# Modulated mixer layers, attention and mLSTM block, then top-two expert routing

A Trainium2 kernel in Tile, and a series of changes to it. Each change is traced through the code, then its result is given.

The kernel runs two modulated layers over input and context, then a block with rotary attention and mLSTM heads, and ends in a grouped mixture of experts with a final norm. Large weights stream through `raw_load`, which walks a list of pool slots, and most linear layers use a three-product float32r split on the tensor engine. After routing, `gather` selects up to 32 tokens per expert with one-hot matmuls, and each of eight trips over `q` computes four experts while, on all but the last trip, the next group's inputs are already being gathered. `scatter_matrix` builds the matrix whose matmuls return weighted results into `res`, and `overflow` handles experts with more than `CAP` tokens. Dependencies between engines are tracked from program order, and each tag's buffer count limits how many of its tiles are alive together.

## The kernel

This version passes the check below. Parts that the changes do not touch are left out, as marked.

~~~python
from contextlib import ExitStack
from itertools import chain
import concourse.bass as bass
import concourse.tile as tile
from concourse import mybir
from concourse.bass import ds
from concourse._compat import with_exitstack
F32 = mybir.dt.float32
F32R = mybir.dt.float32r
I32 = mybir.dt.int32
AF = mybir.ActivationFunctionType
OP = mybir.AluOpType
AX = mybir.AxisListType
PSUM = bass.MemoryType.PSUM
D = 1024
KD = 8
FF = 22
FBLK = ((0, 8), (8, 7), (15, 7))
EPS = 1e-6
DEPTH = 2
CAP = 32
FILL = ((1, 1, 1, 1, 1, 1, 1), (0, 0, 0, 1, 0, 1, 1))
LATE = (2, 2)
EARLY, LAST, HP2 = 6, 6, 8
SIDE = ((12, 1.7), (3, 0.6))
RATIO = (2.5, 4)
TWO_PI = (6.28125, 0.0019350051879882812, 3.019916050561733e-07)
INV_2PI = 0.15915494309189535
HALF_PI = 1.5707963267948966
PI_IN = 3.1415925
MAGIC = 12582912.0
COLS = {}
_n = 0
for _name, _w in (
# ... lines 35 to 39 left out
    + [(f"pool_scale{l}", 2) for l in range(DEPTH)]
    + [("b_ada2", 48), ("norm1_g", 8), ("norm2_g", 8), ("norm_f_g", 8), ("conv_w", 32), ("conv_b", 8),
       ("attn_g", 4), ("mlstm_g", 4), ("b_gate", 1), ("invf", 1), ("sign", 1)]
):
    COLS[_name] = (_n, _w)
    _n += _w
NCOLS = _n
@with_exitstack
def network(ctx: ExitStack, tc: tile.TileContext, a, out, dbg=None):
    nc = tc.nc
    PE, ACT, DVE, POOL = nc.tensor, nc.scalar, nc.vector, nc.gpsimd
    cst = ctx.enter_context(tc.tile_pool(name="cst", bufs=1))
    rawp = ctx.enter_context(tc.tile_pool(name="rawp", bufs=6))
    psum = ctx.enter_context(tc.tile_pool(name="psum", bufs=1, space=PSUM))
    def load(name, shape, dtype=F32):
        t = cst.tile(shape, dtype, name=name + "_sb", tag=name)
        nc.sync.dma_start(t, a[name])
        return t
# ... lines 58 to 61 left out
    res = cst.tile([128, KD, 256], F32, name="res")
    def r_(k, s):
        return (res if s == 0 else resc)[:, k]
    onescol = cst.tile([128, 1], F32, name="onescol")
    POOL.memset(onescol, 1.0)
    mhalf = cst.tile([128, 16], F32, name="mhalf")
    POOL.memset(mhalf, -0.5)
    def col(name, i=0, n=None):
        o, w = COLS[name]
        return cols[:, o + i:o + i + (n or 1)]
    def colv(name):
        o, w = COLS[name]
        return cols[:, o:o + w]
    raws, turn = [(rawp, "raw")] * 6, [0]
    def more_raw(name, n):
        p = ctx.enter_context(tc.tile_pool(name=name, bufs=n, reuse_waits="tile"))
        t = turn[0] % len(raws)
        raws[:] = raws[t:] + raws[:t] + [(p, "raw")] * n
        turn[0] = 0
    def raw_load(src, n):
        pool, tag = raws[turn[0] % len(raws)]
        turn[0] += 1
        t = pool.tile([128, 2048], F32, name="raw", tag=tag)
        nc.sync.dma_start(t[:, :n], src)
        return t
    def psmm():
        return psum.tile([128, 512], F32, name="mm", tag="mm", bufs=3)
    def pstp():
        return psum.tile([128, 512], F32, name="tp", tag="tp", bufs=2)
    ACT.activation(silu_c, silu_c, AF.Silu)
    mod = [cst.tile([128, 48, 2], F32, name=f"mod{i}") for i in range(3)]
    POOL.memset(mod[2], 0.0)
    def ada(i, j, pool):
        finish(ada_steps(i, j, pool))
    def ada_steps(i, j, pool):
        ps = psum.tile([128, 512], F32, name="ada", tag="ada")
# ... lines 98 to 104 left out
        r = pool.tile([128, 512], F32, name="adar", tag="adar", bufs=1)
# ... lines 106 to 113 left out
    def ada_dve_steps(i, j, pool):
        nv = 2 if i < 2 else 1
        accs = [pool.tile([128, 512], F32, name=f"dv{c}", tag=f"dv{c}", bufs=1) for c in range(nv)]
        for u in range(2):
            w = raw_load(a["w_ada"][i, j, u], 2048)
            for g in range(4):
                for c, ac in enumerate(accs):
                    sc, ws = silu_c[:, 0 if i < 2 else 1, 4 * u + g, c:c + 1], w[:, 512 * g:512 * g + 512]
                    if u + g == 0:
                        DVE.tensor_scalar(ac, ws, sc, None, op0=OP.mult)
                    else:
                        DVE.scalar_tensor_tensor(ac, ws, sc, ac, op0=OP.mult, op1=OP.add)
                yield
        for c, ac in enumerate(accs):
            pt = pstp()
            for q in range(4):
                PE.transpose(pt[:, 128 * q:128 * q + 128], ac[:, 128 * q:128 * q + 128], ident)
            v = mod[i][:, 4 * j:4 * j + 4, c]
            DVE.reduce_sum(out=v, in_=pt.rearrange("p (q t) -> p q t", q=4), axis=AX.X)
            DVE.tensor_tensor(out=v, in0=v, in1=col(f"b_ada{i}", 4 * j, 4), op=OP.add)
    def scale_half(t, i, sec, gname, h):
        s = slice(4 * h, 4 * h + 4)
        DVE.scalar_tensor_tensor(t[:, s], mod[i][:, 8 * sec + 4 * h:8 * sec + 4 * h + 4, :], 1.0,
                                 colv(gname)[:, s, None].to_broadcast([128, 4, 2]), op0=OP.add, op1=OP.mult)
    def scale_cols(i, sec, gname):
        t = cst.tile([128, KD, 2], F32, name=f"A{i}_{sec}")
        for h in range(2):
            scale_half(t, i, sec, gname, h)
        return t
    def split(p, raw, n):
        wh = p.wp.tile([128, 1024], F32R, name="wh", tag="wh")
        wl = p.wp.tile([128, 1024], F32R, name="wl", tag="wl")
        ACT.activation(wh[:, :n], raw, AF.Copy)
        p.count += 1
        eng = POOL if p.share and p.count % p.share == 0 else DVE
        eng.tensor_tensor(out=wl[:, :n], in0=raw, in1=wh[:, :n], op=OP.subtract)
        return wh, wl
    def linear_steps(p, raw, kc, hh, hl, n, first=0, every=2):
        wh, wl = split(p, raw, kc * 128)
        ps = psmm()
        for kk in range(kc):
            k = (kk + first) % kc
            s = slice(128 * k, 128 * k + 128)
            for i, (w, h) in enumerate(((wh, hh), (wh, hl), (wl, hh))):
                PE.matmul(ps[:, :n], w[:, s], h[k][:, :n],
                          start=kk == 0 and i == 0, stop=kk == kc - 1 and i == 2)
            if kk % every == every - 1 and kk < kc - 1:
                yield
        return ps
    def finish(steps):
        while True:
            try:
                next(steps)
            except StopIteration as e:
                return e.value
    def linear(*a, **k):
        return finish(linear_steps(*a, **k))
    def rstd(p, acc, n):
        nt = n // 128
        pt = pstp()
        for c in range(nt):
            PE.matmul(pt[:, c:c + 1], acc[:, 128 * c:128 * c + 128], onescol, start=True, stop=True)
        ms = p.wk.tile([128, 4], F32, name="ms")
        DVE.tensor_scalar(ms[:, :nt], pt[:, :nt], 1.0 / D, EPS, op0=OP.mult, op1=OP.add)
        rs = p.wk.tile([128, 4], F32, name="rs")
        POOL.tensor_tensor(out=rs[:, :nt], in0=ms[:, :nt], in1=mhalf[:, :nt], op=OP.pow)
        return rs
    def rstd_bc(p, acc, n):
        rs = rstd(p, acc, n)
        return rows(rs, n // 128)
    def rows(rs, nt):
        bc = pstp()
        for c in range(nt):
            PE.transpose(bc[:, 128 * c:128 * c + 128], rs[:, c:c + 1].to_broadcast([128, 128]), ident)
        return bc
    def sq_acc(p, acc, k, parts):
        c = slice(256 * parts[0], 256 * parts[-1] + 256)
        sq = acc if k == 0 else p.wk.tile([128, p.n], F32, name="sq", tag="sq", bufs=p.sq)
        for s in parts:
            ACT.activation(sq[:, 256 * s:256 * s + 256], r_(k, s), AF.Square)
        if k:
            DVE.tensor_tensor(out=acc[:, c], in0=acc[:, c], in1=sq[:, c], op=OP.add)
    def new_acc(p):
        return p.wk.tile([128, p.n], F32, name="acc", tag="acc", bufs=1)
    def htiles(p):
        return (p.hp.tile([128, p.n], F32R, name="hh", tag="hh"), p.hp.tile([128, p.n], F32R, name="hl", tag="hl"))
    def modulated(p, acc, n, A, i, sec, mid=None):
        bc = rstd_bc(p, acc, n)
        hh, hl = [], []
        for k in range(KD):
            if k == 4 and mid:
                mid()
            t = p.wk.tile([128, p.n], F32, name="t", tag="t")
# ... lines 207 to 216 left out
    def split_act(p, src, n, scale=None, dst=None):
        h1, h2 = dst or htiles(p)
        if scale is None:
            ACT.activation(h1[:, :n], src, AF.Copy)
            DVE.tensor_tensor(out=h2[:, :n], in0=src, in1=h1[:, :n], op=OP.subtract)
        else:
            ACT.activation(h1[:, :n], src, AF.Copy, scale=scale)
            DVE.scalar_tensor_tensor(h2[:, :n], src, scale, h1[:, :n], op0=OP.mult, op1=OP.subtract)
        return h1, h2
    rope2 = cst.tile([128, 2, 256], F32, name="rope2")
    acc2 = rope2[:, 1]
    def rope_tables(wk):
        ang = wk.tile([128, 2, 256], F32, name="ang", tag="p")
        kf = wk.tile([128, 256], F32, name="kf", tag="p")
# ... lines 231 to 247 left out
    def fill(p, n):
        for _ in range(n):
            if todo:
                ada(*todo.pop(0), p.wk)
    class Pools:
        share = count = 0
        sq = 2
    with ExitStack() as b1:
        hp = b1.enter_context(tc.tile_pool(name="hp", bufs=8))
        ap_ = b1.enter_context(tc.tile_pool(name="actp", bufs=20))
        wp = b1.enter_context(tc.tile_pool(name="wp", bufs=3))
        wk = b1.enter_context(tc.tile_pool(name="wk", bufs=2))
        c1 = b1.enter_context(tc.tile_pool(name="c1", bufs=1))
        resc = c1.tile([128, KD, 256], F32, name="resc")
        def load1(name, shape, src=None):
            t = c1.tile(shape, F32, name=name + "_sb", tag=name)
            nc.sync.dma_start(t, a[name] if src is None else src)
            return t
        P1 = Pools()
        P1.hp, P1.wp, P1.wk, P1.n = hp, wp, wk, 512
        nc.sync.dma_start(res, a["xT"])
        nc.sync.dma_start(resc, a["ctxT"])
        acc = new_acc(P1)
        for s in range(2):
            for k in range(KD):
                sq_acc(P1, acc, k, (s,))
        fill(P1, 2)
        A1 = cst.tile([128, KD, 2], F32, name="A0_1")
        scale_half(A1, 0, 1, "g_mix0", 0)
        first = []
        def second():
            first.append(raw_load(a["w_in"][0, 0], 2048))
            fill(P1, 2)
            scale_half(A1, 0, 1, "g_mix0", 1)
        hh, hl = modulated(P1, acc, 512, A1, 0, 0, second)
        for l in range(DEPTH):
            n = 512 if l == 0 else 256
            ns = n // 256
            if l:
                hh, hl = modulated(P1, acc, 512, scale_cols(l, 1, f"g_mix{l}"), l, 0)
                fill(P1, 2)
            if dbg is not None and f"h{l}" in dbg:
                for k in range(KD):
                    nc.sync.dma_start(dbg[f"h{l}"][:, k], hh[k].bitcast(F32))
            held = [None]
            def project(i):
                if i % 2 == 0:
                    held[0] = first.pop() if first else raw_load(a["w_in"][l, i // 2], 2048)
                o = 1024 * (i % 2)
                return linear_steps(P1, held[0][:, o:o + 1024], KD, hh, hl, 512 if i < 2 else n)
            def head_norm(ps, m, gain):
                t = ap_.tile([128, 512], F32, name="qt", tag="a")
                sq = wk.tile([128, 512], F32, name="sq")
# ... lines 301 to 306 left out
                st = wk.tile([128, 2, 8], F32, name="st")
# ... lines 308 to 310 left out
            def head_norm2(t, st, m, gain, key=False):
                mc = m // 128
                stw = wk.tile([128, 4, 128], F32, name="stw", tag="sq")
# ... lines 314 to 320 left out
                sw = wk.tile([128, 256], F32, name="sw")
# ... lines 322 to 326 left out
            def stacked(t, m, key):
                S = [ap_.tile([128, 512], F32R, name=f"S{b}", tag="a") for b in range(2)]
                low = ap_.tile([128, 512], F32R, name="low", tag="a") if key else None
# ... lines 330 to 339 left out
            if l == 0:
# ... lines 341 to 344 left out
                upad = c1.tile([128, 2, 2, 272], F32, name="upad")
                POOL.memset(upad, 0.0)
            ps = finish(project(1))
            vT = ap_.tile([128, 512], F32, name="vT", tag="a")
# ... lines 349 to 352 left out
            vtok = ap_.tile([128, 512], F32, name="vtok", tag="a")
# ... lines 354 to 359 left out
            def softmax(p, sc, nt, nk):
                mx = wk.tile([128, 4, 2], F32, name="mx", bufs=4)
# ... lines 362 to 373 left out
            def score(o, i, b, qc, kc):
                q, r = qT[i][0][b], slice(64 * b, 64 * b + 64)
                PE.matmul(o, q[:, qc], kS[b][:, kc], start=True, stop=False)
                PE.matmul(o, q[r, qc], klow[r, kc], start=False, stop=True)
            def scores():
                return psum.tile([128, 512], F32, name="sc", tag="sc", bufs=2)
            def attend(i, s, b, t):
                sc = psum.tile([128, 512], F32, name="sc", tag="sc", bufs=2)
# ... lines 382 to 387 left out
                p = wk.tile([128, 512], F32, name="p")
# ... lines 389 to 391 left out
            def weigh(p, i, s, b, t):
                pt = pstp()
                if s == 0:
                    if t == 0:
                        PT[b] = [ap_.tile([128, 2, 256], F32, name="pT", tag="a") for _ in range(2)]
# ... lines 397 to 401 left out
                else:
                    PT[b] = [ap_.tile([128, 2, 256], F32, name="pT", tag="a")]
# ... lines 404 to 418 left out
                if s == ns - 1:
                    dst = [ap_.tile([128, 512], F32R, name="ma", tag="a") for _ in range(2)]
# ... lines 421 to 434 left out
            def pooling(z):
                U = upad[:, z]
                d = wk.tile([128, 2, 256], F32, name="pd", tag="t")
                for s in range(ns):
                    w = wk.tile([128, 2, 272], F32, name="pw", bufs=1)
# ... lines 440 to 451 left out
            def fourier(z):
                ab = [ap_.tile([128, 2, 256], F32, name="ab", tag="a") for _ in range(ns)]
# ... lines 454 to 467 left out
                ft = wk.tile([128, 512], F32, name="t")
# ... lines 469 to 473 left out
            def other():
                def modulation(step):
                    for _ in range(FILL[l][step]):
                        yield from ada_steps(*todo.pop(0), P1.wk)
                        yield
# ... lines 479 to 496 left out
                for i in range(8, 10):
                    ps = yield from project(i)
                    uf[i - 8] = t = ap_.tile([128, 512], F32, name="uf", tag="a")
# ... lines 500 to 533 left out
            def tick():
                nonlocal credit
                credit += SIDE[l][1]
                while credit >= 1:
                    credit -= 1
                    next(side, None)
# ... lines 540 to 542 left out
            for bi, (f0, fn) in enumerate(FBLK):
                ah, al = [], []
                for f in range(f0, f0 + fn):
# ... lines 546 to 548 left out
                    sg = wk.tile([128, 512], F32, name="sg", tag="t")
# ... lines 550 to 552 left out
                    h1 = ap_.tile([128, 512], F32R, name="ah", tag="a")
                    h2 = ap_.tile([128, 512], F32R, name="al", tag="a")
                    ACT.activation(h1[:, :n], sg[:, :n], AF.Copy)
                    DVE.tensor_tensor(out=h2[:, :n], in0=sg[:, :n], in1=h1[:, :n], op=OP.subtract)
                    ah.append(h1)
                    al.append(h2)
                    tick()
                for u in range(4):
                    w = fn * 128
                    raw = raw_load(a[f"w_dn{bi}"][l, u], 2 * w)
                    for e in range(2):
# ... lines 564 to 566 left out
                        for s in range(ns):
                            c = slice(256 * s, 256 * s + 256)
                            DVE.scalar_tensor_tensor(r_(k, s), ps[:, c], mod[l][:, 40 + k, s:s + 1], r_(k, s),
                                                     op0=OP.mult, op1=OP.add)
                        if bi == len(FBLK) - 1 and l == 0:
                            sq_acc(P1, acc, k, (0, 1))
            list(side)
    A1 = scale_cols(2, 1, "norm1_g")
    more_raw("rawp2", EARLY)
    tokp = ctx.enter_context(tc.tile_pool(name="tokp", bufs=1))
    lg = tokp.tile([128, 2, 36], F32, name="lg")
    rs2 = tokp.tile([128, 2], F32, name="rs2")
    big = ctx.enter_context(tc.tile_pool(name="big", bufs=1))
    def eight(i, name):
        return big.tile([128, 2048], F32, name=name, tag=f"big{i}")
    with ExitStack() as b2:
        P2 = Pools()
        P2.hp = b2.enter_context(tc.tile_pool(name="hp2", bufs=HP2))
        P2.wp = b2.enter_context(tc.tile_pool(name="wp2", bufs=3))
        P2.wk = wk = b2.enter_context(tc.tile_pool(name="wk2", bufs=2))
        P2.n, P2.share = 256, 3
        c2 = b2.enter_context(tc.tile_pool(name="c2", bufs=1))
        qk_m = eight(0, "qk_m").rearrange("p (c t) -> p c t", t=256)
        vn = eight(1, "vn")
        v_m = vn[:, 0:1024].rearrange("p (t c) -> p t c", t=2)
        nraw = vn[:, 1024:2048].rearrange("p (c t) -> p c t", t=256)
        qk_a = eight(2, "qk_a").rearrange("p (c t) -> p c t", t=256)
        va = eight(3, "va")
        v_a = va[:, 0:1024].rearrange("p (t c) -> p t c", t=2)
        araw = va[:, 1024:2048].rearrange("p (c t) -> p c t", t=256)
        def load2(name, shape, src=None):
            t = c2.tile(shape, F32, name=name + "_sb", tag=name)
            nc.sync.dma_start(t, a[name] if src is None else src)
            return t
        acc = new_acc(P2)
# ... lines 602 to 630 left out
        s8 = c2.tile([128, 4, 8], F32, name="s8")
# ... lines 632 to 640 left out
        mc = c2.tile([128, 5, 4], F32, name="mcols")
        DVE.tensor_copy(mc, pc[:, 0:20].rearrange("p (a b) -> p a b", b=4))
        def pair(u):
            raw = raw_load(a["w_in2"][u], 2048)
            for e in range(2):
                yield 2 * u + e, linear(P2, raw[:, 1024 * e:1024 * e + 1024], KD, hh, hl, 256)
# ... lines 647 to 664 left out
        def conv(u):
            for i, ps in pair(u):
                up = wk.tile([128, 260], F32, name="up", tag="sq")
# ... lines 668 to 670 left out
                t = wk.tile([128, 256], F32, name="cv", tag="t")
# ... lines 672 to 675 left out
        def roped(u):
            for i, ps in pair(u):
                t = qk_a[:, i - 8]
                ACT.activation(t, ps[:, 0:256], AF.Copy)
                sw = wk.tile([128, 256], F32, name="sw")
                DVE.stream_shuffle(sw, t, [(x + 16) % 32 for x in range(32)])
                DVE.tensor_tensor(out=sw, in0=sw, in1=rope2[:, 1], op=OP.mult)
                DVE.tensor_tensor(out=t, in0=t, in1=rope2[:, 0], op=OP.mult)
                DVE.tensor_tensor(out=t, in0=t, in1=sw, op=OP.add)
        def gates_o(u):
            for i, ps in pair(u):
                ACT.activation(o_m[:, i - 16], ps[:, 0:256], AF.Tanh, scale=0.5)
                DVE.tensor_scalar(o_m[:, i - 16], o_m[:, i - 16], 0.5, 0.5, op0=OP.mult, op1=OP.add)
        em = c2.tile([128, 2, 4], F32, name="em")
        sds = [None] * 4
        ACT.activation(em, mc[:, 3:5], AF.Exp, scale=-1.0)
        def mlstm_scores(h):
            pb = pstp()
            PE.matmul(pb[:, 0:256], ident[0:4, h:h + 1].to_broadcast([4, 128]), Mt, start=True, stop=True)
            dm = wk.tile([128, 384], F32, name="dm", tag="p")
# ... lines 696 to 699 left out
            ps = psum.tile([128, 512], F32, name="sc", tag="sc", bufs=2)
            PE.matmul(ps[:, 0:256], qk_m[:, 4 + h, c0], qk_m[:, h], start=True, stop=True)
            PE.matmul(ps[:, 256:384], qk_m[:, 4 + h, c1_], qk_m[:, h, c1_], start=True, stop=True)
            sds[h] = sd = wk.tile([128, 384], F32, name="sd", tag="p0")
            DVE.scalar_tensor_tensor(sd, ps[:, 0:384], 128.0 ** -0.5, dm, op0=OP.mult, op1=OP.mult)
        def mlstm_sums(h):
            sd = sds[h]
            pn = psum.tile([128, 512], F32, name="ada", tag="ada")
# ... lines 708 to 716 left out
            sq = wk.tile([128, 256], F32, name="sq2", tag="sq")
# ... lines 718 to 730 left out
        def mlstm_out(h):
            bc = pstp()
            for t in range(2):
                PE.transpose(bc[:, 128 * t:128 * t + 128], s8[:, h, 4 + t:5 + t].to_broadcast([128, 128]), ident)
            hm = nraw[:, h]
            DVE.scalar_tensor_tensor(hm, hm, col("mlstm_g", h), bc[:, 0:256], op0=OP.mult, op1=OP.mult)
            DVE.tensor_tensor(out=hm, in0=hm, in1=o_m[:, h], op=OP.mult)
            yh[4 + h], yl[4 + h] = split_act(P2, hm, 256)
        rsum = c2.tile([128, 4, 4], F32, name="rsum")
        s16 = c2.tile([128, 4, 4], F32, name="s16")
        pos = [None] * 4
        def att_scores(i):
            pos[i] = [None] * 2
            for b in range(2):
                r = slice(64 * b, 64 * b + 64)
                sc = psum.tile([128, 512], F32, name="sc", tag="sc", bufs=2)
                PE.matmul(sc[:, 0:128], qk_a[r, i, 0:128], qk_a[r, 4 + i, 0:128], start=True, stop=True)
                PE.matmul(sc[:, 128:384], qk_a[r, i, 128:256], qk_a[r, 4 + i, 0:256], start=True, stop=True)
                pos[i][b] = p = wk.tile([128, 384], F32, name="p", tag=f"p{b}")
                DVE.tensor_tensor(out=p, in0=sc[:, 0:384], in1=cmask, op=OP.add)
                mx = wk.tile([128, 2], F32, name="mx", bufs=4)
# ... lines 752 to 757 left out
        def att_sums(i):
            po = psum.tile([128, 512], F32, name="ada", tag="ada")
            PT = []
            for b in range(2):
# ... lines 762 to 765 left out
                pT = wk.tile([128, 384], F32, name="pT", tag="p")
# ... lines 767 to 775 left out
            sq = wk.tile([128, 256], F32, name="sq2", tag="sq")
# ... lines 777 to 787 left out
        def att_out(i):
            stw = wk.tile([128, 2, 128], F32, name="stw", tag="sq")
            DVE.tensor_copy(stw.rearrange("p a (b c) -> p a b c", b=2),
                            rsum[:, i].rearrange("p (a b) -> p a b", a=2)[:, :, :, None].to_broadcast([128, 2, 2, 64]))
            bc = pstp()
            for t in range(2):
                PE.transpose(bc[:, 128 * t:128 * t + 128], stw[:, t], ident)
            at = araw[:, i]
            DVE.scalar_tensor_tensor(at, at, col("attn_g", i), bc[:, 0:256], op0=OP.mult, op1=OP.mult)
            yh[i], yl[i] = split_act(P2, at, 256)
# ... lines 798 to 814 left out
        def route(k):
            pt = pstp()
            for c in range(2):
                PE.matmul(pl[0:36, 0:256], wrA[:, k + c], res[:, k + c], start=k + c == 0, stop=k + c == KD - 1)
                for t in range(2):
                    PE.transpose(pt[:, 256 * t + 128 * c:256 * t + 128 * c + 128],
                                 res[:, k + c, 128 * t:128 * t + 128], ident)
            ACT.activation(xtok[:, :, 128 * k:128 * k + 256], pt.rearrange("p (t d) -> p t d", t=2), AF.Copy)
# ... lines 823 to 865 left out
        A2 = scale_cols(2, 4, "norm2_g")
        rc = silu_c.rearrange("p a k c -> p (a k c)")
        ACT.dma_start(rc[:, 0:452], a["rconst"])
        wr, rbias, tri = rc[:, 0:288].rearrange("p (k n) -> p k n", k=KD), rc[:, 288:324], rc[:, 324:452]
        ones = onescol.to_broadcast([128, 128])
        wrA = wk.tile([128, KD, 36], F32, name="wrA", tag="p")
        rsum2 = wk.tile([128, 36], F32, name="rsum2", tag="t")
        DVE.tensor_tensor(out=wrA, in0=wr, in1=mod[2][:, 24:32, 0:1].to_broadcast([128, KD, 36]), op=OP.mult)
        DVE.reduce_sum(out=rsum2, in_=wrA.rearrange("p k n -> p n k"), axis=AX.X)
        pb = pstp()
        PE.matmul(pb[:, 0:36], ones, rsum2, start=True, stop=True)
        DVE.tensor_tensor(out=rbias, in0=rbias, in1=pb[:, 0:36], op=OP.add)
        DVE.tensor_tensor(out=wrA, in0=wr, in1=A2[:, :, 0:1].to_broadcast([128, KD, 36]), op=OP.mult)
        pl = psum.tile([128, 512], F32, name="sc", tag="sc", bufs=2)
        xtok = eight(0, "xtok").rearrange("p (t d) -> p t d", t=2)
        list(project_out(0))
        rs = rstd(P2, acc2, 256)
        DVE.tensor_copy(rs2, rs[:, 0:2])
        lt = wk.tile([36, 256], F32, name="lt", tag="sq")
        ACT.activation(lt, pl[0:36, 0:256], AF.Copy)
        lp = pstp()
        for t in range(2):
            PE.transpose(lp[:, 36 * t:36 * t + 36], lt[:, 128 * t:128 * t + 128], ident[0:36, 0:36])
        for t in range(2):
            DVE.scalar_tensor_tensor(lg[:, t], lp[:, 36 * t:36 * t + 36], rs2[:, t:t + 1], rbias, op0=OP.mult, op1=OP.add)
    late = ctx.enter_context(tc.tile_pool(name="late", bufs=1))
    rk = late.tile([128, 2, 32], F32, name="rk")
    wt = late.tile([128, 2, 4, 8], F32, name="wt")
    cnt = late.tile([128, 33], I32, name="cnt")
    iota = late.tile([128, 40], F32, name="iota")
    ACT.dma_start(iota, a["iota"])
    P3 = Pools()
    P3.wk = wk = ctx.enter_context(tc.tile_pool(name="wk3", bufs=2))
    P3.n = 256
    c3 = ctx.enter_context(tc.tile_pool(name="c3", bufs=1))
    more_raw("rawp3", LAST)
    raws[2 + EARLY:2 + EARLY] = [(big, "big1"), (big, "big2")]
    raws[6 + EARLY:6 + EARLY] = [(big, "big3")]
    if True:
        def small(name, *shape):
            return c3.tile([128, *shape], F32, name=name)
        def first_max(x, n, name):
            m = small(name + "m", 2)
            DVE.reduce_max(out=m, in_=x, axis=AX.X)
            o = small(name, 2, n)
            DVE.tensor_tensor(out=o, in0=x, in1=m[:, :, None].to_broadcast([128, 2, n]), op=OP.is_equal)
            DVE.tensor_tensor(out=o, in0=o, in1=iota[:, None, 32:32 + n].to_broadcast([128, 2, n]), op=OP.mult)
            km = small(name + "k", 2)
            DVE.reduce_max(out=km, in_=o, axis=AX.X)
            DVE.tensor_tensor(out=o, in0=o, in1=km[:, :, None].to_broadcast([128, 2, n]), op=OP.is_equal)
            return o, m
        gl = lg[:, :, 0:4]
        goh, gm = first_max(gl, 4, "goh")
        ge = small("ge", 2, 4)
        DVE.tensor_tensor(out=ge, in0=gl, in1=gm[:, :, None].to_broadcast([128, 2, 4]), op=OP.subtract)
        ACT.activation(ge, ge, AF.Exp)
        wg = small("wg", 2)
        DVE.reduce_sum(out=wg, in_=ge, axis=AX.X)
        DVE.reciprocal(wg, wg)
        E = small("E", 2, 4, 8)
        DVE.tensor_tensor(out=E, in0=lg[:, :, 4:36].rearrange("p t (g e) -> p t g e", g=4),
                          in1=goh[:, :, :, None].to_broadcast([128, 2, 4, 8]), op=OP.mult)
        el = small("el", 2, 8)
        DVE.reduce_sum(out=el, in_=E.rearrange("p t g e -> p t e g"), axis=AX.X)
        oh1, e1 = first_max(el, 8, "oh1")
        DVE.scalar_tensor_tensor(el, oh1, -1e38, el, op0=OP.mult, op1=OP.add)
        oh2, e2 = first_max(el, 8, "oh2")
        w1, w2 = small("w1", 2), small("w2", 2)
        DVE.tensor_tensor(out=w2, in0=e2, in1=e1, op=OP.subtract)
        ACT.activation(w2, w2, AF.Exp)
        DVE.tensor_scalar(w1, w2, 1.0, None, op0=OP.add)
        DVE.reciprocal(w1, w1)
        DVE.tensor_tensor(out=w1, in0=w1, in1=wg, op=OP.mult)
        DVE.tensor_tensor(out=w2, in0=w2, in1=w1, op=OP.mult)
        asg, tmp = small("asg", 2, 4, 8), small("tmp", 2, 8)
        def outer(o, e):
            DVE.tensor_tensor(out=o, in0=goh[:, :, :, None].to_broadcast([128, 2, 4, 8]),
                              in1=e[:, :, None, :].to_broadcast([128, 2, 4, 8]), op=OP.mult)
        DVE.tensor_tensor(out=tmp, in0=oh1, in1=oh2, op=OP.add)
        outer(asg, tmp)
        DVE.tensor_tensor(out=oh1, in0=oh1, in1=w1[:, :, None].to_broadcast([128, 2, 8]), op=OP.mult)
        DVE.tensor_tensor(out=oh2, in0=oh2, in1=w2[:, :, None].to_broadcast([128, 2, 8]), op=OP.mult)
        DVE.tensor_tensor(out=tmp, in0=oh1, in1=oh2, op=OP.add)
        outer(wt, tmp)
        asg, wt = (x.rearrange("p t g e -> p t (g e)") for x in (asg, wt))
        pr = pstp()
        PE.matmul(pr[:, 0:32], tri, asg[:, 0], start=True, stop=True)
        PE.matmul(pr[:, 32:64], ones, asg[:, 0], start=True, stop=False)
        PE.matmul(pr[:, 32:64], tri, asg[:, 1], start=False, stop=True)
        DVE.scalar_tensor_tensor(rk, pr[:, 0:64].rearrange("p (a b) -> p a b", b=32), 1.0, asg,
                                 op0=OP.add, op1=OP.mult)
        def slots(t, e0, n, o):
            DVE.tensor_tensor(out=o.rearrange("p (e s) -> p e s", s=32),
                              in0=rk[:, t, e0:e0 + n, None].to_broadcast([128, n, 32]),
                              in1=iota[:, None, 0:32].to_broadcast([128, n, 32]), op=OP.is_equal)
        def gather(q):
            OH = c3.tile([128, 2, 128], F32, name="OH", bufs=2)
            for t in range(2):
                slots(t, 4 * q, 4, OH[:, t])
                DVE.tensor_scalar(OH[:, t], OH[:, t], rs2[:, t:t + 1], None, op0=OP.mult)
            for k in range(KD):
                ps = psum.tile([128, 512], F32, name="sc", tag="sc", bufs=2)
                for t in range(2):
                    PE.matmul(ps[:, 0:128], xtok[:, t, 128 * k:128 * k + 128], OH[:, t], start=t == 0, stop=t == 1)
                x = late.tile([128, 128], F32, name="XG", bufs=16)
                scale, shift = A2[:, k, 0:1], mod[2][:, 24 + k, 0:1]
                if k % 2:
                    ACT.activation(x, ps[:, 0:128], AF.Identity, bias=shift, scale=scale)
                else:
                    DVE.tensor_scalar(x, ps[:, 0:128], scale, shift, op0=OP.mult, op1=OP.add)
                yield x
        def scatter_matrix(q):
            o = wk.tile([128, 2, 128], F32, name="ohw", tag="sq")
            for t in range(2):
                slots(t, 4 * q, 4, o[:, t])
                ot = o[:, t].rearrange("p (e s) -> p e s", s=32)
                DVE.tensor_tensor(out=ot, in0=ot, in1=wt[:, t, 4 * q:4 * q + 4, None].to_broadcast([128, 4, 32]),
                                  op=OP.mult)
            pt = pstp()
            for t in range(2):
                PE.transpose(pt[:, 128 * t:128 * t + 128], o[:, t], ident)
            WT = rope2[:, 0]
            DVE.tensor_copy(WT, pt[:, 0:256])
            return WT
        this = gather(0)
        XG = [next(this)]
        pr = pstp()
        for t in range(2):
            PE.matmul(pr[:, 0:32], ones, asg[:, t], start=t == 0, stop=t == 1)
        DVE.tensor_copy(cnt[:, 0:32], pr[:, 0:32])
        DVE.reduce_max(out=cnt[:, 32:33], in_=pr[:, 0:32], axis=AX.X)
    def overflow():
        with ExitStack() as bo:
            dr = bo.enter_context(tc.tile_pool(name="ovd", bufs=1, space=bass.MemoryType.DRAM))
            wrow = wk.tile([32, 256], F32, name="wrow", tag="sq")
            h2T = lambda k: xtok[:, :, 128 * k:128 * k + 128]
            bc = wk.tile([128, 256], F32, name="bc", tag="sq")
            ACT.activation(bc, rows(rs2, 2)[:, 0:256], AF.Copy)
            for k in range(0, KD, 2):
                pt = pstp()
                for c in range(4):
                    d = 128 * (k + c // 2)
                    PE.transpose(pt[:, 128 * c:128 * c + 128], xtok[:, c % 2, d:d + 128], ident)
                for c in range(2):
                    h, o = h2T(k + c), 256 * c
                    DVE.scalar_tensor_tensor(h, pt[:, o:o + 256].rearrange("p (t d) -> p t d", t=2),
                                             A2[:, k + c, 0:1], bc.rearrange("p (t d) -> p t d", t=2),
                                             op0=OP.mult, op1=OP.mult)
                    ACT.activation(h, h, AF.Identity, bias=mod[2][:, 24 + k + c, 0:1])
            DVE.scalar_tensor_tensor(wo, rk, float(CAP), wt, op0=OP.is_gt, op1=OP.mult)
            pt = pstp()
            for t in range(2):
                PE.transpose(pt[0:32, 128 * t:128 * t + 128], wo[:, t], ident)
            DVE.tensor_copy(wrow, pt[0:32, 0:256])
            wd = dr.tile([8, 4, 256], F32, name="wd")
            nc.sync.dma_start(wd.rearrange("q e t -> (q e) t"), wrow)
            w13 = eight(2, "w13").rearrange("p (k m c) -> p k m c", k=KD, m=2)
            wa = eight(3, "wa").rearrange("p (a f t) -> p a f t", a=2, f=4)
            w2, act = wa[:, 0], wa[:, 1]
            with tc.For_i(0, 8) as q:
                for e in range(4):
                    p, j = divmod(e, 2)
                    n = nc.values_load(cnt[0:1, ds(q * 4 + e, 1)], min_val=0, max_val=256)
                    with tc.If(n > CAP):
                        nc.sync.dma_start(wb, wd[ds(q, 1), e, :].to_broadcast([128, 256]))
                        for f in range(4):
                            ps = [psmm(), psmm()]
                            for m in range(2):
                                o = 1024 * j + 512 * m + 128 * f
                                src = a["w13"][ds(q, 1), :, p, :, o:o + 128]
                                nc.sync.dma_start(w13[:, :, m], src.rearrange("o k p f -> p (o k) f"))
                                for k in range(KD):
                                    PE.matmul(ps[m][:, 0:256], w13[:, k, m], h2T(k),
                                              start=k == 0, stop=k == KD - 1)
                            ACT.activation(act[:, f], ps[0][:, 0:256], AF.Silu)
                            DVE.tensor_tensor(out=act[:, f], in0=act[:, f], in1=ps[1][:, 0:256], op=OP.mult)
                            DVE.tensor_tensor(out=act[:, f], in0=act[:, f], in1=wb, op=OP.mult)
                        for k in range(KD):
                            o = 128 * (k % 2)
                            if k % 2 == 0:
                                m, s = k // 4, slice(128 * (k % 4), 128 * (k % 4) + 256)
                                for h in range(2):
                                    src = a["w2"][ds(q, 1), m, h, p, :, j, :, s]
                                    nc.sync.dma_start(w2[:, 2 * h:2 * h + 2], src.rearrange("o p f c -> p (o f) c"))
                            ps = psmm()
                            for f in range(4):
                                PE.matmul(ps[:, 0:256], w2[:, f, o:o + 128], act[:, f], start=f == 0, stop=f == 3)
                            DVE.scalar_tensor_tensor(res[:, k], ps[:, 0:256], mod[2][:, 40 + k, 0:1],
                                                     res[:, k], op0=OP.mult, op1=OP.add)
    if True:
        for q in range(8):
# ... lines 1057 to 1059 left out
            for k in range(KD):
                XG += [next(this)] if len(XG) <= k else []
                after += [x for x in (next(ahead, None),) if x is not None]
                for p in range(2):
                    raw = raw_load(a["w13"][q, k, p], 2048)
                    for m in range(2):
                        for j in range(2):
                            e = 2 * p + j
                            PE.matmul(pgu[m][32 * e:32 * e + 32, :], XG[k][:, 32 * e:32 * e + 32],
                                      raw[:, 1024 * j + 512 * m:1024 * j + 512 * m + 512],
                                      start=k == 0, stop=k == KD - 1)
            if q == 0:
                raws[:] = [r for r in raws if r[0] is not big]
                turn[0] -= 3
                ay = eight(1, "ay")
                aT, wo = ay[:, 0:512], ay[:, 1536:1600].rearrange("p (t e) -> p t e", t=2)
                wb = ay[:, 1600:1856]
            XG = after
            WT = scatter_matrix(q)
            g = silu_c.rearrange("p a k c -> p (a k c)")
            ACT.activation(g, pgu[0], AF.Silu)
            DVE.tensor_tensor(out=g, in0=g, in1=pgu[1], op=OP.mult)
            pt = pstp()
            for c in range(4):
                PE.transpose(pt[:, 128 * c:128 * c + 128], g[:, 128 * c:128 * c + 128], ident)
            DVE.tensor_copy(aT, pt)
            py = [psum.tile([128, 512], F32, name="sc", tag="sc", bufs=2) for _ in range(2)]
            for m in range(2):
                for h in range(2):
                    for p in range(2):
                        raw = raw_load(a["w2"][q, m, h, p].rearrange("p j f c -> p (j f c)"), 2048)
                        for i in range(2):
                            f = 2 * h + i
                            for j in range(2):
                                e = 2 * p + j
                                PE.matmul(py[m][32 * e:32 * e + 32, :], aT[:, 128 * f + 32 * e:128 * f + 32 * e + 32],
                                          raw[:, 1024 * j + 512 * i:1024 * j + 512 * i + 512],
                                          start=f == 0, stop=f == 3)
                y = ay[:, 512 + 512 * m:1024 + 512 * m]
                if m:
                    DVE.tensor_copy(y, py[m])
                else:
                    ACT.activation(y, py[m], AF.Copy)
                for c in range(2):
                    po = pstp()
                    for e in range(2):
                        s = 256 * c + 128 * e
                        PE.matmul(po[:, 256 * e:256 * e + 256], y[:, s:s + 128], WT, start=True, stop=True)
                    for e in range(2):
                        k = 4 * m + 2 * c + e
                        DVE.scalar_tensor_tensor(res[:, k], po[:, 256 * e:256 * e + 256], mod[2][:, 40 + k, 0:1],
                                                 res[:, k], op0=OP.mult, op1=OP.add)
                        if q == 7:
                            sq_acc(P3, acc2, k, (0,))
            if q == 6:
                most = nc.values_load(cnt[0:1, 32:33], min_val=0, max_val=256)
                with tc.If(most > CAP):
                    overflow()
        bc = rstd_bc(P3, acc2, 256)
        for k in range(KD):
            DVE.scalar_tensor_tensor(res[:, k], res[:, k], col("norm_f_g", k), bc[:, 0:256], op0=OP.mult, op1=OP.mult)
            if k % 2:
                nc.sync.dma_start(out[:, k - 1:k + 1], res[:, k - 1:k + 1])
def layout(inp):
    import numpy as np
    f = lambda n: np.asarray(inp[n])
    A = {}
    chunks = lambda v: v.reshape(-1, 128).T
    A["xT"] = f("x")[0].T.reshape(KD, 128, 256).transpose(1, 0, 2)
    A["ctxT"] = f("ctx")[0].T.reshape(KD, 128, 256).transpose(1, 0, 2)
    cv = np.zeros((128, 2, KD, 32), np.float32)
    cv[:, 0, :, 0] = chunks(f("c")[0])
    cv[:, 0, :, 1] = chunks(f("c_ctx"))
    cv[:, 1, :, 0] = chunks(f("c_2")[0])
    A["cvec"] = cv
    ada = np.concatenate([f("w_ada"), f("w_ada_2")])
    A["w_ada"] = ada.reshape(3, 2, 4, 128, 12, 512).transpose(0, 4, 1, 3, 2, 5).reshape(3, 12, 2, 128, 2048)
    def ntiles(w, per=2):
        k, n = w.shape
        w = w.reshape(k // 128, 128, n // (128 * per), per, 128)
        return w.transpose(2, 1, 3, 0, 4).reshape(n // (128 * per), 128, -1)
    qperm = np.concatenate([np.r_[64 * i:64 * i + 64, 64 * (i + 4):64 * (i + 4) + 64] for i in range(4)])
    inperm = np.r_[512:768, qperm, 768:1280]
# ... lines 1143 to 1150 left out
    def put(name, v):
        o, w = COLS[name]
        cols[:, o:o + w] = v
    for l in range(DEPTH):
# ... lines 1155 to 1157 left out
        put(f"q_gain{l}", np.tile(f("q_gain")[l], 2)[:, None])
        put(f"k_gain{l}", np.tile(f("k_gain")[l], 2)[:, None])
# ... lines 1160 to 1197 left out
    def blockdiag(w):
        o = np.zeros((DEPTH, 128, 2, 128), np.float32)
        for g in range(4):
            r = 64 * (g % 2)
            o[:, r:r + 64, g // 2, r:r + 64] = w[:, g]
        return o
# ... lines 1204 to 1224 left out
    dt = np.stack([np.cos(th), -np.sin(th)]) / 128
    A["dftt"] = dt.reshape(2, 2, 128, 256).transpose(2, 0, 1, 3).reshape(128, 4, 256).astype(np.float32)
    ic = np.zeros((128, 2, 256))
    for g, w in enumerate((2, 4, 8, 16)):
# ... lines 1229 to 1231 left out
    q = np.arange(128)
    late = np.where(q[None] > q[:, None], -1e30, 0.0)
    A["cmask"] = np.concatenate([late, np.zeros((128, 128)), late], 1).astype(np.float32)
    A["tmask"] = (-late.T).astype(np.float32)
    A["iota"] = np.broadcast_to(np.r_[1:33, 8:0:-1], (128, 40)).astype(np.float32)
    return {k: np.ascontiguousarray(v) for k, v in A.items()}
def kernel(**inputs):
    import numpy as np
    import concourse.bacc as bacc
    from concourse.bass_utils import run_bass_kernel_spmd
    arrays = {f"{k}_in": v for k, v in layout(inputs).items()}
    nc = bacc.Bacc("TRN2", target_bir_lowering=False, num_devices=1)
    args = {k[:-3]: nc.dram_tensor(k, v.shape, mybir.dt.from_np(v.dtype), kind="ExternalInput").ap()
            for k, v in arrays.items()}
    out = nc.dram_tensor("out", (128, KD, 256), F32, kind="ExternalOutput").ap()
    with tile.TileContext(nc) as tc:
        network(tc, args, out)
    r = run_bass_kernel_spmd(nc, [arrays], core_ids=[0])
    return np.ascontiguousarray(r.results[0]["out"].transpose(2, 1, 0).reshape(1, 256, D))
~~~

## The check

Each version is built for the chip and then run in the instruction-level simulator with its race detector on. The run must end, and the outputs must be finite and agree with the reference within bounds. A version can fail by a data race (a PSUM bank conflict among them), a semaphore race, a deadlock, NaN or inf, wrong values, a read of memory that it has not written, or a refusal by the build. The simulator fills memory that was never written with NaN and refuses most reads of bytes that still belong to an earlier tile. Tile gives a tile its slot at its first write; tiles of one tag take their slots in the order in which the code first writes them, while other ready work may be reordered; a deadlock over slots is found when the kernel is built.

## Change 1, to the kernel above

~~~diff
--- before.py
+++ after.py
@@ -1,3 +1,4 @@
+import math
 from contextlib import ExitStack
 from itertools import chain
 import concourse.bass as bass
@@ -21,7 +22,7 @@
 CAP = 32
 FILL = ((1, 1, 1, 1, 1, 1, 1), (0, 0, 0, 1, 0, 1, 1))
 LATE = (2, 2)
-EARLY, LAST, HP2 = 6, 6, 8
+EARLY, LAST, HP2, RING = 6, 7, 8, 9
 SIDE = ((12, 1.7), (3, 0.6))
 RATIO = (2.5, 4)
 TWO_PI = (6.28125, 0.0019350051879882812, 3.019916050561733e-07)
@@ -136,7 +137,7 @@
         DVE.scalar_tensor_tensor(t[:, s], mod[i][:, 8 * sec + 4 * h:8 * sec + 4 * h + 4, :], 1.0,
                                  colv(gname)[:, s, None].to_broadcast([128, 4, 2]), op0=OP.add, op1=OP.mult)
     def scale_cols(i, sec, gname):
-        t = cst.tile([128, KD, 2], F32, name=f"A{i}_{sec}")
+        t = cst.tile([128, KD, 2], F32, name="A", bufs=2)
         for h in range(2):
             scale_half(t, i, sec, gname, h)
         return t
@@ -272,7 +273,7 @@
             for k in range(KD):
                 sq_acc(P1, acc, k, (s,))
         fill(P1, 2)
-        A1 = cst.tile([128, KD, 2], F32, name="A0_1")
+        A1 = cst.tile([128, KD, 2], F32, name="A", bufs=2)
         scale_half(A1, 0, 1, "g_mix0", 0)
         first = []
         def second():
@@ -573,9 +574,8 @@
             list(side)
     A1 = scale_cols(2, 1, "norm1_g")
     more_raw("rawp2", EARLY)
-    tokp = ctx.enter_context(tc.tile_pool(name="tokp", bufs=1))
-    lg = tokp.tile([128, 2, 36], F32, name="lg")
-    rs2 = tokp.tile([128, 2], F32, name="rs2")
+    spare = [m.rearrange("p j c -> p (j c)") for m in mod[:2]]
+    rs2 = spare[0][:, 64:66]
     big = ctx.enter_context(tc.tile_pool(name="big", bufs=1))
     def eight(i, name):
         return big.tile([128, 2048], F32, name=name, tag=f"big{i}")
@@ -886,12 +886,14 @@
         lp = pstp()
         for t in range(2):
             PE.transpose(lp[:, 36 * t:36 * t + 36], lt[:, 128 * t:128 * t + 128], ident[0:36, 0:36])
+        lg = rc[:, 0:72].rearrange("p (t n) -> p t n", t=2)
         for t in range(2):
             DVE.scalar_tensor_tensor(lg[:, t], lp[:, 36 * t:36 * t + 36], rs2[:, t:t + 1], rbias, op0=OP.mult, op1=OP.add)
     late = ctx.enter_context(tc.tile_pool(name="late", bufs=1))
-    rk = late.tile([128, 2, 32], F32, name="rk")
-    wt = late.tile([128, 2, 4, 8], F32, name="wt")
+    rk = spare[0][:, 0:64].rearrange("p (t e) -> p t e", t=2)
+    wt = spare[1][:, 0:64].rearrange("p (t g e) -> p t g e", t=2, g=4)
     cnt = late.tile([128, 33], I32, name="cnt")
+    ring, place = late.tile([128, RING, 128], F32, name="XG"), [0]
     iota = late.tile([128, 40], F32, name="iota")
     ACT.dma_start(iota, a["iota"])
     P3 = Pools()
@@ -902,42 +904,46 @@
     raws[2 + EARLY:2 + EARLY] = [(big, "big1"), (big, "big2")]
     raws[6 + EARLY:6 + EARLY] = [(big, "big3")]
     if True:
-        def small(name, *shape):
-            return c3.tile([128, *shape], F32, name=name)
-        def first_max(x, n, name):
-            m = small(name + "m", 2)
+        used = [72]
+        def small(*shape):
+            n = math.prod(shape)
+            o, used[0] = used[0], used[0] + n
+            names = "abc"[:len(shape)]
+            return rc[:, o:o + n].rearrange(f"p ({' '.join(names)}) -> p {' '.join(names)}", **dict(zip(names, shape)))
+        def first_max(x, n):
+            m = small(2)
             DVE.reduce_max(out=m, in_=x, axis=AX.X)
-            o = small(name, 2, n)
+            o = small(2, n)
             DVE.tensor_tensor(out=o, in0=x, in1=m[:, :, None].to_broadcast([128, 2, n]), op=OP.is_equal)
             DVE.tensor_tensor(out=o, in0=o, in1=iota[:, None, 32:32 + n].to_broadcast([128, 2, n]), op=OP.mult)
-            km = small(name + "k", 2)
+            km = small(2)
             DVE.reduce_max(out=km, in_=o, axis=AX.X)
             DVE.tensor_tensor(out=o, in0=o, in1=km[:, :, None].to_broadcast([128, 2, n]), op=OP.is_equal)
             return o, m
         gl = lg[:, :, 0:4]
-        goh, gm = first_max(gl, 4, "goh")
-        ge = small("ge", 2, 4)
+        goh, gm = first_max(gl, 4)
+        ge = small(2, 4)
         DVE.tensor_tensor(out=ge, in0=gl, in1=gm[:, :, None].to_broadcast([128, 2, 4]), op=OP.subtract)
         ACT.activation(ge, ge, AF.Exp)
-        wg = small("wg", 2)
+        wg = small(2)
         DVE.reduce_sum(out=wg, in_=ge, axis=AX.X)
         DVE.reciprocal(wg, wg)
-        E = small("E", 2, 4, 8)
+        E = small(2, 4, 8)
         DVE.tensor_tensor(out=E, in0=lg[:, :, 4:36].rearrange("p t (g e) -> p t g e", g=4),
                           in1=goh[:, :, :, None].to_broadcast([128, 2, 4, 8]), op=OP.mult)
-        el = small("el", 2, 8)
+        el = small(2, 8)
         DVE.reduce_sum(out=el, in_=E.rearrange("p t g e -> p t e g"), axis=AX.X)
-        oh1, e1 = first_max(el, 8, "oh1")
+        oh1, e1 = first_max(el, 8)
         DVE.scalar_tensor_tensor(el, oh1, -1e38, el, op0=OP.mult, op1=OP.add)
-        oh2, e2 = first_max(el, 8, "oh2")
-        w1, w2 = small("w1", 2), small("w2", 2)
+        oh2, e2 = first_max(el, 8)
+        w1, w2 = small(2), small(2)
         DVE.tensor_tensor(out=w2, in0=e2, in1=e1, op=OP.subtract)
         ACT.activation(w2, w2, AF.Exp)
         DVE.tensor_scalar(w1, w2, 1.0, None, op0=OP.add)
         DVE.reciprocal(w1, w1)
         DVE.tensor_tensor(out=w1, in0=w1, in1=wg, op=OP.mult)
         DVE.tensor_tensor(out=w2, in0=w2, in1=w1, op=OP.mult)
-        asg, tmp = small("asg", 2, 4, 8), small("tmp", 2, 8)
+        asg, tmp = small(2, 4, 8), small(2, 8)
         def outer(o, e):
             DVE.tensor_tensor(out=o, in0=goh[:, :, :, None].to_broadcast([128, 2, 4, 8]),
                               in1=e[:, :, None, :].to_broadcast([128, 2, 4, 8]), op=OP.mult)
@@ -967,7 +973,7 @@
                 ps = psum.tile([128, 512], F32, name="sc", tag="sc", bufs=2)
                 for t in range(2):
                     PE.matmul(ps[:, 0:128], xtok[:, t, 128 * k:128 * k + 128], OH[:, t], start=t == 0, stop=t == 1)
-                x = late.tile([128, 128], F32, name="XG", bufs=16)
+                x = ring[:, (8 * q - 8 + k) % RING] if q else acc2[:, 128 * (k % 2):128 * (k % 2) + 128]
                 scale, shift = A2[:, k, 0:1], mod[2][:, 24 + k, 0:1]
                 if k % 2:
                     ACT.activation(x, ps[:, 0:128], AF.Identity, bias=shift, scale=scale)
~~~

The change moves the router's small tiles into `silu_c` and the used `mod` tiles, shares two `A` slots, replaces the `XG` tiles with a nine-block `ring` plus `acc2`, and raises `LAST` to 7. Two things are to be checked: whether each `ring` or `acc2` block is read for the last time before it is rewritten, and whether `lg` and the `small` slices overlay only dead columns of `rc`.

At `q == 0` step `k`, `gather(0)` fills `acc2` block `k % 2`, with block 0 filled before the loop by `XG = [next(this)]`. The matmuls of step `k` read it, and step `k + 2` rewrites it behind them in program order, so the tracked write-after-read edge protects it. On trip `q`, `next(ahead, None)` serves group `q + 1` and writes ring number 8q + k. Nine earlier is 8(q - 1) + k - 1, group `q`'s block `k - 1`, read one step before. For `k = 0` it is the preceding group's block 7, read on the previous trip's last step. Every block is read out before reuse.

`rc` holds `wr` in 0:288, `rbias` in 288:324 and `tri` in 324:452. Both products into `wrA` read `wr` before `lg` is written to 0:72, and the `lg` writes read `rbias` before any `small` slice. The slices take 12 + 8 + 2 + 64 + 16 + 20 + 20 + 4 + 64 + 16 = 226 columns, 72 to 298. `tri` stays whole for `pr`, and `g` overwrites `silu_c` only after `cnt` has used `asg`.

Verdict: it passes the check.

Result: the version passed the check.

## Change 2, on top of change 1

~~~diff
--- before.py
+++ after.py
@@ -22,7 +22,7 @@
 CAP = 32
 FILL = ((1, 1, 1, 1, 1, 1, 1), (0, 0, 0, 1, 0, 1, 1))
 LATE = (2, 2)
-EARLY, LAST, HP2, RING = 6, 7, 8, 9
+EARLY, LAST, HP2 = 6, 7, 8
 SIDE = ((12, 1.7), (3, 0.6))
 RATIO = (2.5, 4)
 TWO_PI = (6.28125, 0.0019350051879882812, 3.019916050561733e-07)
@@ -574,8 +574,9 @@
             list(side)
     A1 = scale_cols(2, 1, "norm1_g")
     more_raw("rawp2", EARLY)
-    spare = [m.rearrange("p j c -> p (j c)") for m in mod[:2]]
-    rs2 = spare[0][:, 64:66]
+    tokp = ctx.enter_context(tc.tile_pool(name="tokp", bufs=1))
+    lg = tokp.tile([128, 2, 36], F32, name="lg")
+    rs2 = tokp.tile([128, 2], F32, name="rs2")
     big = ctx.enter_context(tc.tile_pool(name="big", bufs=1))
     def eight(i, name):
         return big.tile([128, 2048], F32, name=name, tag=f"big{i}")
@@ -886,14 +887,12 @@
         lp = pstp()
         for t in range(2):
             PE.transpose(lp[:, 36 * t:36 * t + 36], lt[:, 128 * t:128 * t + 128], ident[0:36, 0:36])
-        lg = rc[:, 0:72].rearrange("p (t n) -> p t n", t=2)
         for t in range(2):
             DVE.scalar_tensor_tensor(lg[:, t], lp[:, 36 * t:36 * t + 36], rs2[:, t:t + 1], rbias, op0=OP.mult, op1=OP.add)
     late = ctx.enter_context(tc.tile_pool(name="late", bufs=1))
-    rk = spare[0][:, 0:64].rearrange("p (t e) -> p t e", t=2)
-    wt = spare[1][:, 0:64].rearrange("p (t g e) -> p t g e", t=2, g=4)
+    rk = mod[0].rearrange("p j c -> p (j c)")[:, 0:64].rearrange("p (t e) -> p t e", t=2)
+    wt = mod[1].rearrange("p j c -> p (j c)")[:, 0:64].rearrange("p (t g e) -> p t g e", t=2, g=4)
     cnt = late.tile([128, 33], I32, name="cnt")
-    ring, place = late.tile([128, RING, 128], F32, name="XG"), [0]
     iota = late.tile([128, 40], F32, name="iota")
     ACT.dma_start(iota, a["iota"])
     P3 = Pools()
@@ -904,7 +903,7 @@
     raws[2 + EARLY:2 + EARLY] = [(big, "big1"), (big, "big2")]
     raws[6 + EARLY:6 + EARLY] = [(big, "big3")]
     if True:
-        used = [72]
+        used = [0]
         def small(*shape):
             n = math.prod(shape)
             o, used[0] = used[0], used[0] + n
@@ -965,7 +964,7 @@
                               in0=rk[:, t, e0:e0 + n, None].to_broadcast([128, n, 32]),
                               in1=iota[:, None, 0:32].to_broadcast([128, n, 32]), op=OP.is_equal)
         def gather(q):
-            OH = c3.tile([128, 2, 128], F32, name="OH", bufs=2)
+            OH = c3.tile([128, 2, 128], F32, name="OH", bufs=1)
             for t in range(2):
                 slots(t, 4 * q, 4, OH[:, t])
                 DVE.tensor_scalar(OH[:, t], OH[:, t], rs2[:, t:t + 1], None, op0=OP.mult)
@@ -973,7 +972,7 @@
                 ps = psum.tile([128, 512], F32, name="sc", tag="sc", bufs=2)
                 for t in range(2):
                     PE.matmul(ps[:, 0:128], xtok[:, t, 128 * k:128 * k + 128], OH[:, t], start=t == 0, stop=t == 1)
-                x = ring[:, (8 * q - 8 + k) % RING] if q else acc2[:, 128 * (k % 2):128 * (k % 2) + 128]
+                x = late.tile([128, 128], F32, name="XG", bufs=10)
                 scale, shift = A2[:, k, 0:1], mod[2][:, 24 + k, 0:1]
                 if k % 2:
                     ACT.activation(x, ps[:, 0:128], AF.Identity, bias=shift, scale=scale)
~~~

The change returns `lg` and `rs2` to `tokp`, takes expert inputs from ten `XG` tiles in place of `ring` and `acc2`, and gives `OH` one buffer. Two things are to be checked: whether ten `XG` slots cover all blocks live at once across two gathers, and whether `gather(0)` can release the `OH` slot before `gather(1)` must write it.

At `q == 0` step `k`, one block of `gather(0)` is alive beside blocks 0 to `k` of `gather(1)`, at most 1 + 8 = 9. On a later trip, 8 - k blocks of the current group stand beside k + 1 of the next, again 9. Ten `XG` slots cover that.

`OH` has one slot. `gather(0)` fills it before the loop, and its matmuls for all eight `k` read it, so it is held until the `k = 7` pair has run. The code interleaves the generators: step 0 calls `next(ahead, None)`, which starts `gather(1)`, and only step 1 calls `next(this)` again. Both take `ps` from tag `sc`, whose first writes keep code order: `gather(0)` block 0, `gather(1)` block 0, `gather(0)` block 1.

`gather(0)` block 1 therefore waits for the matmul of `gather(1)` block 0. That matmul waits for the second `OH`. The second `OH` waits for the only slot, and the slot waits for `gather(0)` blocks 1 to 7. The circle is closed, and the build finds no instruction to place.

Verdict: it deadlocks.

Result: the version deadlocked.

~~~text
DeadlockException: Deadlock detected!
Tile raw_10575 (needed by I-10576, InstDMACopy from kernel.py::86) is waiting for a slot of tag 'raw' (without tag= or offset=, a tile's tag is its name) of pool 'rawp' (bufs=6); all of that tag's slots are held by raw_10334, raw_10340, raw_10356, raw_10362, raw_10400, raw_10406.
Tile OH_10280 (needed by I-10281, InstTensorTensor from kernel.py::963) is waiting for a slot of tag 'OH' (without tag= or offset=, a tile's tag is its name) of pool 'c3' (bufs=1); all of that tag's slots are held by OH_10263.
Tile ohw_11153 (needed by I-11154, InstTensorTensor from kernel.py::963) is waiting for a slot of tag 'sq' of pool 'wk3' (bufs=2); all of that tag's slots are held by ohw_10689, ohw_10921.
[cut]
~~~

## Change 3, on top of change 1

This one passes the check and is taken as given; a later change starts from it.

~~~diff
--- before.py
+++ after.py
@@ -890,8 +890,8 @@
         for t in range(2):
             DVE.scalar_tensor_tensor(lg[:, t], lp[:, 36 * t:36 * t + 36], rs2[:, t:t + 1], rbias, op0=OP.mult, op1=OP.add)
     late = ctx.enter_context(tc.tile_pool(name="late", bufs=1))
-    rk = spare[0][:, 0:64].rearrange("p (t e) -> p t e", t=2)
-    wt = spare[1][:, 0:64].rearrange("p (t g e) -> p t g e", t=2, g=4)
+    rk = mod[0].rearrange("p j c -> p (j c)")[:, 0:64].rearrange("p (t e) -> p t e", t=2)
+    wt = mod[1].rearrange("p j c -> p (j c)")[:, 0:64].rearrange("p (t g e) -> p t g e", t=2, g=4)
     cnt = late.tile([128, 33], I32, name="cnt")
     ring, place = late.tile([128, RING, 128], F32, name="XG"), [0]
     iota = late.tile([128, 40], F32, name="iota")
~~~

## Change 4, on top of change 1

~~~diff
--- before.py
+++ after.py
@@ -893,7 +893,7 @@
     rk = spare[0][:, 0:64].rearrange("p (t e) -> p t e", t=2)
     wt = spare[1][:, 0:64].rearrange("p (t g e) -> p t g e", t=2, g=4)
     cnt = late.tile([128, 33], I32, name="cnt")
-    ring, place = late.tile([128, RING, 128], F32, name="XG"), [0]
+    ring = late.tile([128, RING, 128], F32, name="XG")
     iota = late.tile([128, 40], F32, name="iota")
     ACT.dma_start(iota, a["iota"])
     P3 = Pools()
@@ -1090,6 +1090,24 @@
                 PE.transpose(pt[:, 128 * c:128 * c + 128], g[:, 128 * c:128 * c + 128], ident)
             DVE.tensor_copy(aT, pt)
             py = [psum.tile([128, 512], F32, name="sc", tag="sc", bufs=2) for _ in range(2)]
+            if q == 7:
+                gains, diag = (eight(2, "gains")[:, o:o + 1024] for o in (0, 1024))
+                for k in range(KD):
+                    DVE.tensor_scalar(diag[:, 128 * k:128 * k + 128], ident, col("norm_f_g", k), None, op0=OP.mult)
+                for h in range(2):
+                    pt = pstp()
+                    PE.matmul(pt, ones, diag[:, 512 * h:512 * h + 512], start=True, stop=True)
+                    ACT.activation(gains[:, 512 * h:512 * h + 512], pt, AF.Copy)
+                ends = [[psmm(), psmm()], [psmm(), psum.tile([128, 512], F32, name="ada", tag="ada")]]
+                squares = spare[1][:, 64:72].rearrange("p (t c) -> p t c", t=2)
+                def finish_chunk(k):
+                    for t in range(2):
+                        e, c = ends[t][k // 4], 128 * (k % 4)
+                        PE.transpose(e[:, c:c + 128], res[:, k, 128 * t:128 * t + 128], ident)
+                        if k % 2:
+                            sq = wk.tile([128, 256], F32, name="sq", tag="sq")
+                            ACT.activation(sq, e[:, c - 128:c + 128], AF.Square,
+                                           accum_out=squares[:, t, k // 2:k // 2 + 1])
             for m in range(2):
                 for h in range(2):
                     for p in range(2):
@@ -1102,10 +1120,7 @@
                                           raw[:, 1024 * j + 512 * i:1024 * j + 512 * i + 512],
                                           start=f == 0, stop=f == 3)
                 y = ay[:, 512 + 512 * m:1024 + 512 * m]
-                if m:
-                    DVE.tensor_copy(y, py[m])
-                else:
-                    ACT.activation(y, py[m], AF.Copy)
+                ACT.activation(y, py[m], AF.Copy)
                 for c in range(2):
                     po = pstp()
                     for e in range(2):
@@ -1116,16 +1131,21 @@
                         DVE.scalar_tensor_tensor(res[:, k], po[:, 256 * e:256 * e + 256], mod[2][:, 40 + k, 0:1],
                                                  res[:, k], op0=OP.mult, op1=OP.add)
                         if q == 7:
-                            sq_acc(P3, acc2, k, (0,))
+                            finish_chunk(k)
             if q == 6:
                 most = nc.values_load(cnt[0:1, 32:33], min_val=0, max_val=256)
                 with tc.If(most > CAP):
                     overflow()
-        bc = rstd_bc(P3, acc2, 256)
-        for k in range(KD):
-            DVE.scalar_tensor_tensor(res[:, k], res[:, k], col("norm_f_g", k), bc[:, 0:256], op0=OP.mult, op1=OP.mult)
-            if k % 2:
-                nc.sync.dma_start(out[:, k - 1:k + 1], res[:, k - 1:k + 1])
+        ms, rs = spare[1][:, 72:74], spare[1][:, 74:76]
+        DVE.reduce_sum(out=ms, in_=squares, axis=AX.X)
+        DVE.tensor_scalar(ms, ms, 1.0 / D, EPS, op0=OP.mult, op1=OP.add)
+        POOL.tensor_tensor(out=rs, in0=ms, in1=mhalf[:, 0:2], op=OP.pow)
+        o = eight(0, "o").rearrange("p (t d) -> p t d", t=2)
+        for h in range(2):
+            for t in range(2):
+                d = slice(512 * h, 512 * h + 512)
+                DVE.scalar_tensor_tensor(o[:, t, d], ends[t][h], rs[:, t:t + 1], gains[:, d], op0=OP.mult, op1=OP.mult)
+                nc.sync.dma_start(out[t, :, d], o[:, t, d])
 def layout(inp):
     import numpy as np
     f = lambda n: np.asarray(inp[n])
@@ -1249,7 +1269,7 @@
     nc = bacc.Bacc("TRN2", target_bir_lowering=False, num_devices=1)
     args = {k[:-3]: nc.dram_tensor(k, v.shape, mybir.dt.from_np(v.dtype), kind="ExternalInput").ap()
             for k, v in arrays.items()}
-    out = nc.dram_tensor("out", (128, KD, 256), F32, kind="ExternalOutput").ap()
+    out = nc.dram_tensor("out", (2, 128, D), F32, kind="ExternalOutput").ap()
     with tile.TileContext(nc) as tc:
         network(tc, args, out)
     r = run_bass_kernel_spmd(nc, [arrays], core_ids=[0])
~~~

The change transposes `res` into PSUM during the last expert group, normalises it from there per token, and stores `out` as `(2, 128, D)`. Two things are to be checked: whether `gains` and `diag`, from separate `eight(2, "gains")` calls, can share the one `big2` slot in turn, and whether the `transpose(2, 1, 0)` and reshape in `kernel` restore token and feature order from the new `out`.

The generator calls `eight(2, "gains")` twice, so `gains` and `diag` are two tiles on tag `big2` with one slot. `diag` is written first, by eight `DVE.tensor_scalar` calls, and so takes the slot. Its readers are the two `PE.matmul(pt, ones, ...)`, which fill two `pt` tiles, and `tp` has two slots. Neither matmul needs `gains`, so the `h = 1` matmul can go ahead of the waiting `h = 0` copy. Then `diag` is released and both `ACT.activation` copies fill `gains`. The sharing holds.

`out` is now `(2, 128, D)`, and `nc.sync.dma_start(out[t, :, d], o[:, t, d])` stores token 128t + p in row (t, p). That is already token-major. `kernel` still applies `transpose(2, 1, 0)`, giving shape (1024, 128, 2), and flattens it. The 262144 elements fit `(1, 256, D)`, so nothing refuses the reshape.

Flat index n now holds feature n // 256 of token 128(n % 2) + (n % 256) // 2. Result (0, 0, 1) is feature 0 of token 128, where feature 1 of token 0 belongs. The values are finite but scrambled.

Verdict: it gives wrong values.

Result: the version gave wrong values.

~~~text
output 0 (1, 256, 1024): relative error 1.416e+00 (under 2e-2 is asked for); farthest at (0, 20, 593): 51.435909271240234 for -35.049896240234375
~~~

## Change 5, on top of change 3

~~~diff
--- before.py
+++ after.py
@@ -22,7 +22,7 @@
 CAP = 32
 FILL = ((1, 1, 1, 1, 1, 1, 1), (0, 0, 0, 1, 0, 1, 1))
 LATE = (2, 2)
-EARLY, LAST, HP2, RING = 6, 7, 8, 9
+EARLY, LAST, HP2 = 6, 7, 8
 SIDE = ((12, 1.7), (3, 0.6))
 RATIO = (2.5, 4)
 TWO_PI = (6.28125, 0.0019350051879882812, 3.019916050561733e-07)
@@ -574,8 +574,9 @@
             list(side)
     A1 = scale_cols(2, 1, "norm1_g")
     more_raw("rawp2", EARLY)
-    spare = [m.rearrange("p j c -> p (j c)") for m in mod[:2]]
-    rs2 = spare[0][:, 64:66]
+    tokp = ctx.enter_context(tc.tile_pool(name="tokp", bufs=1))
+    lg = tokp.tile([128, 2, 36], F32, name="lg")
+    rs2 = tokp.tile([128, 2], F32, name="rs2")
     big = ctx.enter_context(tc.tile_pool(name="big", bufs=1))
     def eight(i, name):
         return big.tile([128, 2048], F32, name=name, tag=f"big{i}")
@@ -886,14 +887,13 @@
         lp = pstp()
         for t in range(2):
             PE.transpose(lp[:, 36 * t:36 * t + 36], lt[:, 128 * t:128 * t + 128], ident[0:36, 0:36])
-        lg = rc[:, 0:72].rearrange("p (t n) -> p t n", t=2)
         for t in range(2):
             DVE.scalar_tensor_tensor(lg[:, t], lp[:, 36 * t:36 * t + 36], rs2[:, t:t + 1], rbias, op0=OP.mult, op1=OP.add)
     late = ctx.enter_context(tc.tile_pool(name="late", bufs=1))
     rk = mod[0].rearrange("p j c -> p (j c)")[:, 0:64].rearrange("p (t e) -> p t e", t=2)
     wt = mod[1].rearrange("p j c -> p (j c)")[:, 0:64].rearrange("p (t g e) -> p t g e", t=2, g=4)
     cnt = late.tile([128, 33], I32, name="cnt")
-    ring, place = late.tile([128, RING, 128], F32, name="XG"), [0]
+    ring, place = late.tile([128, 10, 128], F32, name="XG"), [0]
     iota = late.tile([128, 40], F32, name="iota")
     ACT.dma_start(iota, a["iota"])
     P3 = Pools()
@@ -965,7 +965,7 @@
                               in0=rk[:, t, e0:e0 + n, None].to_broadcast([128, n, 32]),
                               in1=iota[:, None, 0:32].to_broadcast([128, n, 32]), op=OP.is_equal)
         def gather(q):
-            OH = c3.tile([128, 2, 128], F32, name="OH", bufs=2)
+            OH = c3.tile([128, 2, 128], F32, name="OH", bufs=1)
             for t in range(2):
                 slots(t, 4 * q, 4, OH[:, t])
                 DVE.tensor_scalar(OH[:, t], OH[:, t], rs2[:, t:t + 1], None, op0=OP.mult)
@@ -973,7 +973,8 @@
                 ps = psum.tile([128, 512], F32, name="sc", tag="sc", bufs=2)
                 for t in range(2):
                     PE.matmul(ps[:, 0:128], xtok[:, t, 128 * k:128 * k + 128], OH[:, t], start=t == 0, stop=t == 1)
-                x = ring[:, (8 * q - 8 + k) % RING] if q else acc2[:, 128 * (k % 2):128 * (k % 2) + 128]
+                x = ring[:, place[0] % 10]
+                place[0] += 1
                 scale, shift = A2[:, k, 0:1], mod[2][:, 24 + k, 0:1]
                 if k % 2:
                     ACT.activation(x, ps[:, 0:128], AF.Identity, bias=shift, scale=scale)
~~~

The change returns `lg` and `rs2` to `tokp`, gives `OH` one buffer, and hands out ten `ring` blocks through the shared counter `place`. Two things are to be checked: whether `gather(0)` can finish with the `OH` slot before `gather(1)` must write it, and whether each `ring` block is read for the last time before `place` comes round to it again.

`gather(0)` writes the only `OH` slot before the loop and reads it in the matmuls of all eight blocks, so the slot is free only after block 7. Step 0 of `q == 0` calls `next(ahead, None)`, which starts `gather(1)`, and `next(this)` follows only at step 1. Both take `ps` from tag `sc`, first written in code order: `gather(0)` block 0, `gather(1)` block 0, `gather(0)` block 1. The second of these reads the new `OH`, which waits for the slot. The slot waits for `gather(0)` blocks 1 to 7, and block 1 waits behind the second `ps`. One slot faces two live tiles, the circle closes, and the build deadlocks.

The ring holds a second fault. During `q == 0`, `place` gives `gather(0)` block `k` number 2k and `gather(1)` block `k` number 2k + 1. Number 11, block 5 of `gather(1)`, lands on ring block 1, where block 0 of `gather(1)` still awaits its read at `q == 1`. That would corrupt group 1's input at run time, but the deadlock is met first because it arises while building.

Verdict: it deadlocks.

Result: the version deadlocked.

~~~text
DeadlockException: Deadlock detected!
Tile raw_10558 (needed by I-10559, InstDMACopy from kernel.py::86) is waiting for a slot of tag 'raw' (without tag= or offset=, a tile's tag is its name) of pool 'rawp' (bufs=6); all of that tag's slots are held by raw_10329, raw_10335, raw_10349, raw_10355, raw_10389, raw_10395.
Tile OH_10280 (needed by I-10281, InstTensorTensor from kernel.py::964) is waiting for a slot of tag 'OH' (without tag= or offset=, a tile's tag is its name) of pool 'c3' (bufs=1); all of that tag's slots are held by OH_10264.
Tile ohw_11114 (needed by I-11115, InstTensorTensor from kernel.py::964) is waiting for a slot of tag 'sq' of pool 'wk3' (bufs=2); all of that tag's slots are held by ohw_10666, ohw_10890.
[cut]
~~~
